# A change to a kernel

A Trainium2 kernel in Tile. Each change is traced through the code before it is run; then its result is given, and at the end why.

## The inputs

From the reference program:

~~~python
D_MODEL = 1024
BATCH = 1
SEQ = 512
DEPTH = 2
GRID_W = 64
CTX_LEN = 256
D_MIX = D_MODEL
POOL_WINDOWS = (2, 4, 8, 16)
D_POOL = D_MIX // 4
POOL_GROUP = D_POOL // len(POOL_WINDOWS)
SWA_HEADS = 4
SWA_KV_HEADS = 2
SWA_HEAD_DIM = 64
SWA_WINDOW = 128
BLOCK = 128
MLA_HEADS = 4
MLA_NOPE = 64
MLA_ROPE = 32
MLA_V = 64
MLA_Q_RANK = 256
MLA_KV_RANK = 128
SGU_HEADS = 4
SGU_WIDTH = D_MIX // 4
SGU_HEAD_DIM = SGU_WIDTH // SGU_HEADS
SGU_CHUNK = 128
D_FF = 4 * D_MODEL
ROPE_BASE = 10000.0
DN_ALPHA = (2 * DEPTH) ** 0.25
DN_BETA = (8 * DEPTH) ** -0.25
N_MOD = 6
EPS = 1e-6
W_POOL = D_POOL
W_SWA_Q = SWA_HEADS * SWA_HEAD_DIM
W_MLA_CQ = MLA_Q_RANK
W_SGU = 2 * SGU_WIDTH
W_SWA_KV = SWA_KV_HEADS * SWA_HEAD_DIM
W_MLA_CKV = MLA_KV_RANK
W_MLA_KR = MLA_ROPE
C_POOL = 0
C_SWA_Q = C_POOL + W_POOL
C_MLA_CQ = C_SWA_Q + W_SWA_Q
C_SGU = C_MLA_CQ + W_MLA_CQ
C_KV = C_SGU + W_SGU
C_SWA_K = C_KV
C_SWA_V = C_SWA_K + W_SWA_KV
C_MLA_CKV = C_SWA_V + W_SWA_KV
F32 = jnp.float32
def setup_inputs(seed: int = 0) -> dict:
    key = jax.random.key(seed)
    ks = jax.random.split(key, 32)
    L, D = DEPTH, D_MODEL
    def nrm(i, shape, s):
        return jax.random.normal(ks[i], shape, F32) * s
    gate_offset = jnp.repeat(jnp.array([0., 0., 1., 0., 0., 1.], F32), D)
    return {
        'x': nrm(0, (BATCH, SEQ, D), 1.0),
        'c': nrm(1, (BATCH, D), 1.0),
        'ctx': nrm(2, (BATCH, CTX_LEN, D), 1.0),
        'c_ctx': nrm(3, (D,), 1.0),
        'w_ada': nrm(4, (L, D, N_MOD * D), 0.25 * D ** -0.5),
        'b_ada': nrm(5, (L, N_MOD * D), 0.02) + gate_offset,
        'w_in': nrm(6, (L, D, D_IN), D ** -0.5),
        'pool_w': nrm(7, (L, len(POOL_WINDOWS), POOL_GROUP, POOL_GROUP), POOL_GROUP ** -0.5),
        'pool_scale': 1.0 + nrm(8, (L, D_POOL), 0.1),
        'swa_sink': nrm(9, (L, SWA_HEADS), 0.5),
        'mla_q_norm': 1.0 + nrm(10, (L, MLA_Q_RANK), 0.02),
        'mla_w_uq': nrm(11, (L, MLA_Q_RANK, MLA_HEADS * (MLA_NOPE + MLA_ROPE)), MLA_Q_RANK ** -0.5),
        'mla_kv_norm': 1.0 + nrm(12, (L, MLA_KV_RANK), 0.02),
        'mla_w_ukv': nrm(13, (L, MLA_KV_RANK, MLA_HEADS * (MLA_NOPE + MLA_V)), MLA_KV_RANK ** -0.5),
        'sgu_norm_g': 1.0 + nrm(14, (L, SGU_WIDTH), 0.02),
        'sgu_norm_b': nrm(15, (L, SGU_WIDTH), 0.02),
        'sgu_w': nrm(16, (L, SGU_HEADS, SGU_CHUNK, SGU_CHUNK), SGU_CHUNK ** -0.5),
        'sgu_b': 1.0 + nrm(17, (L, SGU_HEADS, SGU_CHUNK), 0.02),
        'w_out': nrm(18, (L, D_MIX, D), D_MIX ** -0.5 * DN_BETA),
        'ln1_g': 1.0 + nrm(19, (L, D), 0.02),
        'ln1_b': nrm(20, (L, D), 0.02),
        'w_ff1': nrm(21, (L, D, D_FF), D ** -0.5),
        'w_ff2': nrm(22, (L, D_FF, D), D_FF ** -0.5 * DN_BETA),
        'ln2_g': 1.0 + nrm(23, (L, D), 0.02),
        'ln2_b': nrm(24, (L, D), 0.02),
    }
def setup_inputs(seed=0):
    import zlib
    import numpy as np
    out = dict(_drawn_inputs(seed))
    spreads = {}
    factors = {'ctx': 3.365,
     'swa_sink': 35.816,
     'mla_q_norm': 8.0,
     'mla_kv_norm': 8.0,
     'sgu_norm_g': 8.0,
     'sgu_norm_b': 8.0,
     'sgu_b': 8.0}
    for name, (base, spread) in spreads.items():
        noise = np.random.default_rng([zlib.crc32(name.encode()), seed]).standard_normal(out[name].shape)
        drawn = base * np.exp(spread * noise) if base else spread * noise
        out[name] = __import__('jax').numpy.asarray(drawn.astype(out[name].dtype))
    for name, factor in factors.items():
        out[name] = (out[name] * factor).astype(out[name].dtype)
    return out
~~~

## The kernel

This version passes the check below. Parts that the changes do not touch are left out, as marked.

~~~python
import math
from contextlib import ExitStack
import numpy as np
import concourse.bass as bass
import concourse.tile as tile
from concourse import mybir
from concourse.masks import make_identity
F32 = mybir.dt.float32
F32R = mybir.dt.float32r
AF = mybir.ActivationFunctionType
ALU = mybir.AluOpType
AX = mybir.AxisListType
PSUM = bass.MemoryType.PSUM
DRAM = bass.MemoryType.DRAM
D = 1024
NL = 512
NC = 256
LT = NL // 128
CT = NC // 128
KT = D // 128
DEPTH = 2
DFF = 4096
EPS = 1e-6
ALPHA = (2 * DEPTH) ** 0.25
NEG = -1.0e30
SWA_SHUF = [i ^ 16 for i in range(32)]
MLA_SHUF = [i ^ 8 for i in range(32)]
N_RAW = 4
N_W = 8
N_Z = 18
N_T = 6
def _noSync():
    return mybir.DependencyInfo(mybir.DependencyClass.NoSync, mybir.DependencyReason.DATA)
class Trunk:
    def __init__(self, tc, ctx, A, out, dbg=None, stop=None):
        self.tc = tc
        self.nc = tc.nc
        self.A = A
# ... lines 39 to 42 left out
        self.pc = e(tc.tile_pool(name="pc", bufs=1))
        self.px = e(tc.tile_pool(name="px", bufs=6))
        self.pg = e(tc.tile_pool(name="pg", bufs=4))
        self.ph = e(tc.tile_pool(name="ph", bufs=16))
        self.pr = e(tc.tile_pool(name="pr", bufs=N_RAW))
        self.pw = e(tc.tile_pool(name="pw", bufs=N_W))
        self.pz = e(tc.tile_pool(name="pz", bufs=N_Z))
        self.pt = e(tc.tile_pool(name="pt", bufs=N_T))
        self.ps = e(tc.tile_pool(name="ps", bufs=4))
        self.pd = e(tc.tile_pool(name="pd", bufs=1, space=DRAM))
        self.pa = e(tc.tile_pool(name="pa", bufs=3, space=PSUM))
        self.pf = e(tc.tile_pool(name="pf", bufs=1, space=PSUM))
        self.p2 = e(tc.tile_pool(name="p2", bufs=2, space=PSUM))
    def nm(self, s):
        self.n += 1
        return f"{s}_{self.n}"
    def const(self, shape, dt, name):
        return self.pc.tile(shape, dt, name=name, tag=name)
    def X(self, shape, name):
        return self.px.tile(shape, F32, name=self.nm(name), tag="X")
    def G(self, shape, name):
        return self.pg.tile(shape, F32, name=self.nm(name), tag="G")
    def HL(self, name, dt=F32R):
        return self.ph.tile([128, NL], dt, name=self.nm(name), tag="HL")
    def HC(self, name, dt=F32R):
        return self.ph.tile([128, NC], dt, name=self.nm(name), tag="HC")
    def Z(self, name, dt=F32R):
        return self.pz.tile([128, NL + NC], dt, name=self.nm(name), tag="Z")
    def T(self, name, w=NL):
        return self.pt.tile([128, w], F32, name=self.nm(name), tag="T")
    def S1(self, name, w=1):
        return self.ps.tile([128, w], F32, name=self.nm(name), tag=name)
    def PA(self, name):
        return self.pa.tile([128, 512], F32, name=self.nm(name), tag="A")
    def PF(self, name):
        return self.pf.tile([128, 512], F32, name=self.nm(name), tag="F")
    def P2(self, name):
        return self.p2.tile([128, 1024], F32, name=self.nm(name), tag="S")
    def after(self, inst, prev):
        self.tc.add_manual_dep(inst.ins, prev.ins.name, _noSync(), reason="order")
    def mm(self, out, lhsT, rhs, start, stop):
        return self.nc.tensor.matmul(out, lhsT, rhs, start=start, stop=stop)
    def mm3(self, out, a, b, start, stop):
        i = self.mm(out, a[0], b[0], start, False)
        self.mm(out, a[0], b[1], False, False)
        self.last_mm = self.mm(out, a[1], b[0], False, stop)
        return i
    def split(self, hi, lo, src, scale=None):
        nc = self.nc
        if scale is None:
            nc.scalar.activation(out=hi, in_=src, func=AF.Copy)
            nc.vector.tensor_tensor(out=lo, in0=src, in1=hi.bitcast(F32), op=ALU.subtract)
        else:
            nc.scalar.activation(out=hi, in_=src, func=AF.Copy, scale=scale)
            nc.vector.scalar_tensor_tensor(
                out=lo, in0=src, scalar=scale, in1=hi.bitcast(F32), op0=ALU.mult, op1=ALU.subtract
            )
    def load_w(self, pieces, shape, name, gate=None):
        nc = self.nc
        raw = self.pr.tile(shape, F32, name=self.nm("raw" + name), tag="raw")
        for sl, src in pieces:
            nc.sync.dma_start(out=raw[sl], in_=src)
        hi = self.pw.tile(shape, F32R, name=self.nm("hi" + name), tag="W")
        lo = self.pw.tile(shape, F32R, name=self.nm("lo" + name), tag="W")
        i = nc.scalar.activation(out=hi, in_=raw, func=AF.Copy)
        if gate is not None:
            self.after(i, gate)
        nc.vector.tensor_tensor(out=lo, in0=raw, in1=hi.bitcast(F32), op=ALU.subtract)
        return hi, lo
    def rstd(self, out, var, scale=1.0):
        nc = self.nc
        v = self.S1("rv")
        nc.vector.tensor_scalar(out=v, in0=var, scalar1=scale, scalar2=EPS, op0=ALU.mult, op1=ALU.add)
        nc.gpsimd.tensor_tensor(out=out, in0=v, in1=self.mhalf, op=ALU.pow)
    def stats(self, src, chunks):
        nc = self.nc
        st = self.S1("bst", 6 * chunks)
        for i in range(chunks):
            nc.vector.bn_stats(out=st[:, 6 * i:6 * i + 6], in_=src(i))
        mv = self.S1("bmv", 2)
        nc.vector.bn_aggr(out=mv, in_=st)
        rs = self.S1("brs")
        self.rstd(rs, mv[:, 1:2])
        return mv[:, 0:1], rs
    def tr(self, out, in_, ident=None):
        return self.nc.tensor.transpose(out, in_, self.ident if ident is None else ident)
    def dump(self, name, ap):
        if name in self.dbg:
            self.nc.sync.dma_start(out=self.dbg[name], in_=ap)
    def setup(self):
        nc, A = self.nc, self.A
# ... lines 134 to 154 left out
    def setup_late(self):
        nc, A = self.nc, self.A
        self.identR = self.const([128, 128], F32R, "identR")
        nc.vector.tensor_copy(out=self.identR, in_=self.ident)
        mk = self.T("mk", 384)
        nc.sync.dma_start(out=mk, in_=A["mask"])
        self.mask = self.const([128, 384], F32R, "maskR")
        nc.vector.tensor_copy(out=self.mask, in_=mk)
    def ada(self, l, g, parts=((0, 1, 2, 3),), gates=None):
        nc, A = self.nc, self.A
        w = A["w_ada"][l].rearrange("(p k) n -> p k n", k=8)
        bsrc = A["b_ada"][l, 2048 * g:2048 * g + 2048].rearrange("(q j x) -> j q x", q=4, j=4)
        a = self.pc.tile([128, 4, 128], F32, name=self.nm("adaA"), tag="adaA", bufs=2)
        for part in parts:
            ps = self.PF("ada")
            for i, q in enumerate(part):
                c0 = 2048 * g + 512 * q
                for u in range(4):
                    wt = self.pr.tile([128, 2, 512], F32, name=self.nm("wada"), tag="raw")
# ... lines 174 to 186 left out
            bt = self.pr.tile([128, 4, 128], F32, name=self.nm("badab"), tag="raw")
# ... lines 188 to 199 left out
    def ada_cols(self, a, name, plus_one, parts=((0, 1, 2, 3),)):
        nc = self.nc
        mc = self.pc.tile([128, 16, 2], F32, name=self.nm(name), tag=name, bufs=2)
# ... lines 203 to 212 left out
    def gate_rows(self, a, half, streams):
        res = []
        for s in range(streams):
            d = self.pd.tile([1024], F32, name=self.nm("grow"), tag=self.nm("grow"))
            self.nc.sync.dma_start(
                out=d.rearrange("(q j x) -> j q x", q=2, j=4),
                in_=a[16 * s:16 * s + 97:32, 2 * half:2 * half + 2, :],
            )
            res.append(d)
        return res
    def ln_xn(self, x, dst, act=False):
        nc = self.nc
        m, rs = self.stats(lambda i: x[:, 512 * i:512 * i + 512], 2)
        if act:
            nb = self.S1("nmr")
            nc.vector.scalar_tensor_tensor(
                out=nb, in0=m, scalar=-1.0, in1=rs, op0=ALU.mult, op1=ALU.mult
            )
        for lo, hi, d in dst:
            if act:
                nc.scalar.activation(out=d, in_=x[:, lo:hi], func=AF.Identity, scale=rs, bias=nb)
            else:
                nc.vector.tensor_scalar(
                    out=d, in0=x[:, lo:hi], scalar1=m, scalar2=rs, op0=ALU.subtract, op1=ALU.mult
                )
    def affine_ln(self, x, g, b):
        nc = self.nc
        m, rs = self.stats(lambda i: x[:, 512 * i:512 * i + 512], 2)
        nc.vector.scalar_tensor_tensor(out=x, in0=x, scalar=m, in1=g, op0=ALU.subtract, op1=ALU.mult)
        nc.vector.scalar_tensor_tensor(out=x, in0=x, scalar=rs, in1=b, op0=ALU.mult, op1=ALU.add)
    def modT(self, xn, t0, t1, shift, scale, h, kts=range(KT)):
        nc = self.nc
        n = 128 * (t1 - t0)
        for kt in kts:
            pt = self.PA("hT")
            last = None
            for i in reversed(range(t0, t1)):
                j = self.tr(pt[:, 128 * (i - t0):128 * (i - t0) + 128], xn(i, kt))
                if last is not None:
                    self.after(j, last)
                last = j
            hi, lo = (t[:, 128 * t0:128 * t1] for t in h[kt])
            sc, sh = scale(kt), shift(kt)
            full = self.T("hfull")
            nc.scalar.activation(out=hi, in_=pt[:, :n], func=AF.Identity, scale=sc, bias=sh)
            nc.scalar.activation(out=full[:, :n], in_=pt[:, :n], func=AF.Identity, scale=sc, bias=sh)
            nc.vector.tensor_tensor(out=lo, in0=full[:, :n], in1=hi.bitcast(F32), op=ALU.subtract)
    def params(self, l):
        nc, A = self.nc, self.A
        dq = nc.scalar.dma_start
        P = {}
        def t(shape, name):
            return self.pc.tile(shape, F32, name=self.nm(name), tag=name)
        P["gq"] = t([128, 2], "gq")
        dq(out=P["gq"], in_=A["mla_q_norm"][l].rearrange("(k p) -> p k", p=128))
        nc.vector.tensor_scalar(
            out=P["gq"], in0=P["gq"], scalar1=96.0 ** -0.5, scalar2=None, op0=ALU.mult
        )
        P["gkv"] = t([128, 1], "gkv")
        dq(out=P["gkv"], in_=A["mla_kv_norm"][l].rearrange("(p o) -> p o", o=1))
        P["psc"] = t([128, 2], "psc")
        dq(out=P["psc"], in_=A["pool_scale"][l].rearrange("(k p) -> p k", p=128))
        P["sink"] = t([128, 4], "sink")
        dq(out=P["sink"], in_=A["swa_sink"][l].partition_broadcast(128))
        P["sgb"] = t([128, 2, 256], "sgb")
        dq(out=P["sgb"][:, 0, :], in_=A["sgu_norm_g"][l].partition_broadcast(128))
        dq(out=P["sgb"][:, 1, :], in_=A["sgu_norm_b"][l].partition_broadcast(128))
        P["bs"] = t([128, 2, 128], "bs")
        for h in range(4):
            r = 64 * (h % 2)
            dq(out=P["bs"][r:r + 64, h // 2, :], in_=A["sgu_b"][l, h].partition_broadcast(64))
        P["pw"] = t([128, 2, 128], "pw")
        nc.vector.memset(P["pw"], 0.0)
        for g in range(4):
            r = 64 * (g % 2)
            dq(out=P["pw"][r:r + 64, g // 2, r:r + 64], in_=A["pool_w"][l, g])
        P["swa_t"] = self.G([128, 2, 512], "swat")
        dq(out=P["swa_t"], in_=A["rope"][0])
        P["mla_t"] = self.G([128, 2, 512], "mlat")
        dq(out=P["mla_t"], in_=A["rope"][1])
        return P
    def rope(self, x, p0, p1, tab, shuf):
        nc = self.nc
        sh = self.T("rsh")
        nc.vector.stream_shuffle(sh[p0:p1, :NL], x[p0:p1, :NL], shuf)
        nc.vector.tensor_tensor(out=sh[p0:p1, :NL], in0=sh[p0:p1, :NL], in1=tab[p0:p1, 1, :], op=ALU.mult)
        nc.vector.tensor_tensor(out=x[p0:p1, :NL], in0=x[p0:p1, :NL], in1=tab[p0:p1, 0, :], op=ALU.mult)
        nc.vector.tensor_tensor(out=x[p0:p1, :NL], in0=x[p0:p1, :NL], in1=sh[p0:p1, :NL], op=ALU.add)
    def proj_T(self, l, hL, hC, c0, nf, evict, ctx_too, name):
        A = self.A
        w = A["w_in"][l].rearrange("(k p) n -> p k n", p=128)
        ku = 8 // nf
        big = self.P2(name)
# ... lines 306 to 310 left out
        for u in range(nf):
            W = self.load_w(
                [((slice(None),), w[:, ku * u:ku * u + ku, c0:c0 + 128 * nf])], [128, ku, 128 * nf], name
            )
            for f in range(nf):
                st = [[W[i][:, k, 128 * f:128 * f + 128] for i in range(2)] for k in range(ku)]
                for k in range(ku):
                    kt = ku * u + k
                    self.mm3(pl[f], st[k], hL[kt], kt == 0, kt == 7)
                if ctx_too:
                    for k in range(ku):
                        kt = ku * u + k
                        self.mm3(pc[f], st[k], hC[kt], kt == 0, kt == 7)
        for f in range(nf):
            evict(f, pl[f], pc[f] if ctx_too else None)
    def proj_tok(self, l, tiles, cols, ku, evict, name):
        A = self.A
        w = A["w_in"][l].rearrange("(k p) n -> p k n", p=128)
        n = sum(b - a for a, b in cols)
        outs = []
        for i in range(0, LT, 2):
            t = self.P2(name)
            outs += [t[:, 512 * j:512 * j + n] for j in range(2)]
        outs += [self.PA(name)[:, :n] for _ in range(len(tiles) - LT)]
        k0 = 0
        while k0 < 8:
            kn = min(ku, 8 - k0)
            pieces, o = [], 0
            for a, b in cols:
                pieces.append(((slice(None), slice(None), slice(o, o + b - a)), w[:, k0:k0 + kn, a:b]))
                o += b - a
            W = self.load_w(pieces, [128, kn, n], name)
            for (h, i), ps in zip(tiles, outs):
                for k in range(kn):
                    kt = k0 + k
                    s = [h[kt][j][:, 128 * i:128 * i + 128] for j in range(2)]
                    self.mm3(ps, s, [W[j][:, k, :] for j in range(2)], kt == 0, kt == 7)
            k0 += kn
        for j, ps in enumerate(outs):
            evict(j, ps)
    def softmax(self, S, lo, hi, keep):
        nc = self.nc
        nm = self.S1("nmax")
        nc.vector.tensor_reduce(out=nm, in_=S[:, lo:hi], axis=AX.X, op=ALU.max, negate=True)
        self.np = getattr(self, "np", 0) + 1
        if self.np % 3:
            p = self.pw.tile([128, 1024], F32, name=self.nm("p"), tag="W")
        else:
            p = self.G([128, 1024], "p")
        den = self.S1("den")
        self.last_exp = nc.scalar.activation(
            out=p[:, :hi - lo], in_=S[:, lo:hi], func=AF.Exp, bias=nm, accum_out=den
        )
        rec = self.S1("rec")
        nc.vector.reciprocal(out=rec, in_=den)
        nc.gpsimd.tensor_scalar(
            out=p[:, :keep], in0=p[:, :keep], scalar1=rec, scalar2=1.0, op0=ALU.mult, op1=ALU.mult
        )
        return p
# ... lines 370 to 384 left out
    def pv(self, O, pTs, vs, q0):
        nb = len(vs[0])
        for b in range(nb):
            for j in range(2):
                self.last_pv = self.mm(
                    O[64 * j:64 * j + 64, q0:q0 + 128], vs[j][b], pTs[j][:, 128 * b:128 * b + 128],
                    b == 0, b == nb - 1,
                )
    def mixers(self, l, P, hL, hC):
        nc, A = self.nc, self.A
        full = l == 0
        self.qk = []
        tl = [(hL, i) for i in range(LT)]
        tcx = [(hC, i) for i in range(CT)]
        yL, yC = [None] * KT, [None] * KT
        CQ = [self.X([128, 4, 256], "cqL"), self.X([128, 2, 256], "cqC") if full else None]
        VG = [self.G([128, 4, 256], "vgL"), self.G([128, 2, 256], "vgC") if full else None]
        junk = self.const_junk()
        def ev_b(j, ps):
            s, i = (0, j) if j < LT else (1, j - LT)
            ss, rs = self.S1("ssq"), self.S1("rsq")
            nc.scalar.activation(out=junk, in_=ps[:, 0:256], func=AF.Square, accum_out=ss)
# ... lines 407 to 409 left out
            nc.vector.tensor_scalar(
                out=CQ[s][:, i, :], in0=ps[:, 0:256], scalar1=rs, scalar2=None, op0=ALU.mult
            )
            m, r = self.stats(lambda _: v, 1)
            nc.vector.tensor_scalar(out=v, in0=v, scalar1=m, scalar2=r, op0=ALU.subtract, op1=ALU.mult)
            nc.gpsimd.tensor_tensor(out=v, in0=v, in1=P["sgb"][:, 0, :], op=ALU.mult)
            nc.gpsimd.tensor_tensor(out=v, in0=v, in1=P["sgb"][:, 1, :], op=ALU.add)
        self.proj_tok(l, tl + (tcx if full else []), [(512, 768), (1024, 1280)], 2, ev_b, "wb")
        U = [self.Z("u", F32) for _ in range(2)]
        def ev_u(f, pl, pc):
            nc.scalar.activation(out=U[f][:, :NL], in_=pl, func=AF.Gelu)
            if full:
                nc.scalar.activation(out=U[f][:, NL:], in_=pc, func=AF.Gelu)
        self.proj_T(l, hL, hC, 768, 2, ev_u, full, "wu")
        V = self.X([128, 6, 128], "v")
        CKV = self.X([128, 6, 160], "ckv")
        def ev_a(j, ps):
            nc.scalar.activation(out=V[:, j, :], in_=ps[:, 0:128], func=AF.Copy)
            ss, rs = self.S1("ssk"), self.S1("rsk")
            nc.scalar.activation(out=junk[:, :128], in_=ps[:, 128:256], func=AF.Square, accum_out=ss)
            self.rstd(rs, ss, 1.0 / 128)
            nc.vector.tensor_copy(out=CKV[:, j, 128:160], in_=ps[:, 256:288])
            nc.vector.tensor_scalar(
                out=CKV[:, j, 0:128], in0=ps[:, 128:256], scalar1=rs, scalar2=None, op0=ALU.mult
            )
        self.proj_tok(l, tl + tcx, [(1408, 1696)], 3, ev_a, "wa")
        KH = [self.Z("kh") for _ in range(2)]
        KL = [self.Z("kl") for _ in range(2)]
        def k_split(src, g, a, b):
            r = 64 * g
            o = 64 - r
            nc.scalar.activation(out=KH[g][r:r + 64, a:b], in_=src[r:r + 64], func=AF.Copy)
            nc.scalar.activation(out=KH[g][o:o + 64, a:b], in_=src[r:r + 64], func=AF.Copy)
            for d in (r, o):
                nc.vector.tensor_tensor(
                    out=KL[g][d:d + 64, a:b], in0=src[r:r + 64],
                    in1=KH[g][r:r + 64, a:b].bitcast(F32), op=ALU.subtract,
                )
        def ev_k(f, pl, pc):
            kf = self.T("kf")
            nc.scalar.activation(out=kf, in_=pl, func=AF.Copy)
            self.rope(kf, 0, 128, P["swa_t"], SWA_SHUF)
            for g in range(2):
                k_split(kf, g, 0, NL)
                k_split(pc, g, NL, NL + NC)
        self.proj_T(l, hL, hC, 1280, 1, ev_k, True, "wk")
        QS = [self.Z("qs") for _ in range(4)]
        def q_split(src, h, a, b, scale):
            r = 64 * (h % 2)
            o = 64 - r
            hi = QS[h][r:r + 64, a:b]
            nc.scalar.activation(out=hi, in_=src[r:r + 64], func=AF.Copy, scale=scale)
            nc.vector.scalar_tensor_tensor(
                out=QS[h][o:o + 64, a:b], in0=src[r:r + 64], scalar=scale, in1=hi.bitcast(F32),
                op0=ALU.mult, op1=ALU.subtract,
            )
        def ev_q(f, pl, pc):
            qf = self.T("qf")
            nc.scalar.activation(out=qf, in_=pl, func=AF.Copy)
            self.rope(qf, 0, 128, P["swa_t"], SWA_SHUF)
            for j in range(2):
                q_split(qf, 2 * f + j, 0, NL, 0.125)
                if full:
                    q_split(pc, 2 * f + j, NL, NL + NC, 0.125)
# ... lines 474 to 500 left out
        Wk = self.load_w([((slice(None),), A["mla_w_ukv"][l])], [128, 512], "ukv")
        VM = [self.X([128, 4, 256], "vmL"), self.X([128, 2, 256], "vmC")]
# ... lines 503 to 512 left out
        def mla_q(h, gate):
            QH, QL = self.Z("qh"), self.Z("ql")
# ... lines 515 to 536 left out
        def mla_k(h):
            Kh, Kl = self.Z("mkh"), self.Z("mkl")
            for a, b in ((0, NL), (NL, NL + NC)):
                pk = self.PA("uk")
                self.mm3(
                    pk[0:64, :b - a], [Wk[j][:, 128 * h:128 * h + 64] for j in range(2)],
                    [ckT[j][:, a:b] for j in range(2)], True, True,
                )
                self.split(Kh[0:64, a:b], Kl[0:64, a:b], pk[0:64, :b - a])
            self.split(Kh[64:96, :], Kl[64:96, :], krf[64:96, :])
            return Kh, Kl
        def mla_prep(hs, gate):
            q = [mla_q(h, gate) for h in hs]
            return list(zip(q, [mla_k(h) for h in hs]))
        first_qk = [None]
        def out_pair(O, n, ft, stream):
            if stream == 0:
                hi, lo = self.HL("yh"), self.HL("yl")
                yL[ft] = (hi, lo)
            else:
                hi, lo = self.HC("yh"), self.HC("yl")
                yC[ft] = (hi, lo)
            self.split(hi, lo, O[:, :n])
        def swa_pair(g):
            sc = P["sink"]
            O = self.PA("oswa")
            for i in range(LT):
# ... lines 564 to 568 left out
                for j in range(2):
                    h = 2 * g + j
                    S = self.P2("s")
# ... lines 572 to 586 left out
            if full:
                O = self.PA("oswc")
                for i in range(CT):
                    pTs = []
                    for j in range(2):
                        h = 2 * g + j
                        S = self.P2("sc")
# ... lines 594 to 602 left out
        def mla_pair(pr, QK):
            O = self.PA("omla")
            for i in range(LT):
                pTs, vs = [], []
                for j in range(2):
                    h = 2 * pr + j
                    (q, k) = QK[j]
                    S = self.P2("sm")
# ... lines 611 to 623 left out
            if full:
                O = self.PA("omlc")
                for i in range(CT):
                    pTs, vs = [], []
                    for j in range(2):
                        h = 2 * pr + j
                        (q, k) = QK[j]
                        S = self.P2("smc")
# ... lines 632 to 650 left out
    def const_junk(self):
        if not hasattr(self, "_junk"):
            self._junk = self.const([128, 256], mybir.dt.bfloat16, "junk")
        return self._junk
    def pool(self, l, P, hL, hC, yL, yC, full):
        nc, A = self.nc, self.A
        eng = nc.gpsimd
        jobs = []
        def ev(f, pl, pc):
            for stream, ps, n, c0 in ((0, pl, NL, 0), (1, pc, NC, NL)):
                if ps is None:
                    continue
                xp = self.pt.tile([128, NL + 16], F32, name=self.nm("xp"), tag="T")
# ... lines 664 to 670 left out
                a = self.pt.tile([128, NL + 16], F32, name=self.nm("pa"), tag="T")
                b = self.pt.tile([128, NL + 16], F32, name=self.nm("pb"), tag="T")
# ... lines 673 to 689 left out
        def finish():
            for f, stream, n, d in jobs:
                pp = self.PA("pl")
                self.mm(pp[:, :n], P["pw"][:, f, :], d, True, True)
                if stream == 0:
                    y = (self.HL("yh"), self.HL("yl"))
                    yL[f] = y
                else:
                    y = (self.HC("yh"), self.HC("yl"))
                    yC[f] = y
                self.split(y[0], y[1], pp[:, :n], P["psc"][:, f:f + 1])
        return finish
    def sgu(self, l, P, U, VG, yL, yC, full):
        nc, A = self.nc, self.A
        ws = self.T("ws")
# ... lines 705 to 707 left out
        pt = self.PA("wsT")
# ... lines 709 to 712 left out
        for stream, nt in ((0, LT), (1, CT)) if full else ((0, LT),):
            n = 128 * nt
            for f in range(2):
# ... lines 716 to 737 left out
                self.split(y[0], y[1], t[:, :n])
    def out_proj(self, l, yL, yC, x, xc, gl, gc, gate_inst):
        nc, A = self.nc, self.A
        w = A["w_out"][l].rearrange("(k p) n -> p k n", p=128)
        order = [6, 0, 2, 4]
        for n in range(2):
            Ws = [
                self.load_w([((slice(None),), w[:, k:k + 2, 512 * n:512 * n + 512])], [128, 2, 512], "wo",
                            self.last_exp if n == 0 else None)
                for k in order
            ]
            tiles = [(yL, i, x[i], gl) for i in range(LT)]
            if xc is not None:
                tiles += [(yC, i, xc[i], gc) for i in range(CT)]
            for y, i, xt, g in tiles:
                ps = self.PA("wo")
                first = None
                for u, k0 in enumerate(order):
                    for k in range(2):
                        s = [y[k0 + k][j][:, 128 * i:128 * i + 128] for j in range(2)]
                        f = self.mm3(ps, s, [Ws[u][j][:, k, :] for j in range(2)], u == 0 and k == 0,
                                     u == 3 and k == 1)
                        first = first or f
                if n == 0:
                    self.after(first, gate_inst)
                t = self.T("wot")
                sl = slice(512 * n, 512 * n + 512)
                nc.vector.tensor_tensor(out=t, in0=ps, in1=g[:, sl], op=ALU.mult)
                nc.gpsimd.tensor_tensor(out=xt[:, sl], in0=xt[:, sl], in1=t, op=ALU.add)
    def ffn(self, l, hL, hC, x, xc, gl, gc, done):
        nc, A = self.nc, self.A
        w1 = A["w_ff1"][l].rearrange("(k p) n -> p k n", p=128)
        w2 = A["w_ff2"][l].rearrange("(f p) n -> p f n", p=128)
        NCH = DFF // 512
        full = hC is not None
        def ff1(c):
            fs = []
            for f in range(4 * c, 4 * c + 4):
                W = self.load_w([((slice(None),), w1[:, :, 128 * f:128 * f + 128])], [128, 8, 128], "w1")
                ps = self.P2("ff1")
                Wk = [[W[j][:, k, :] for j in range(2)] for k in range(KT)]
                r = self.T("relu", 768)
                n = NL + NC if full else NL
                if c == 0:
                    parts = [(ps[:, 0:256], hL, 0), (ps[:, 512:768], hL, 256)]
                    views = [(r[:, :NL].rearrange("p (b x) -> p b x", b=2),
                              ps.rearrange("p (b x) -> p b x", b=2)[:, :, 0:256])]
                    if full:
                        pc = self.PA("ff1c")[:, :NC]
                        parts.append((pc, hC, 0))
                        views.append((r[:, NL:n], pc))
                else:
                    parts = [(ps[:, :NL], hL, 0)] + ([(ps[:, NL:n], hC, 0)] if full else [])
                    views = [(r[:, :n], ps[:, :n])]
                for o, h, t0 in parts:
                    t1 = t0 + o.shape[-1]
                    for k in range(KT):
                        self.mm3(o, Wk[k], [t[:, t0:t1] for t in h[k]], k == 0, k == 7)
                for o, i in views:
                    nc.scalar.activation(out=o, in_=i, func=AF.Relu)
                hi, lo = self.Z("fh"), self.Z("fl")
                nc.scalar.activation(out=hi[:, :n], in_=r[:, :n], func=AF.Square)
                nc.vector.tensor_tensor(out=r[:, :n], in0=r[:, :n], in1=r[:, :n], op=ALU.mult)
                nc.vector.tensor_tensor(
                    out=lo[:, :n], in0=r[:, :n], in1=hi[:, :n].bitcast(F32), op=ALU.subtract
                )
                fs.append((hi, lo))
            return fs
        tiles = [(128 * i, x[i], gl) for i in range(LT)]
        if full:
            tiles += [(NL + 128 * i, xc[i], gc) for i in range(CT)]
        def ff2_w(c, n):
            return [
                self.load_w(
                    [((slice(None),), w2[:, 4 * c + 2 * u:4 * c + 2 * u + 2, 512 * n:512 * n + 512])],
                    [128, 2, 512], "w2",
                )
                for u in range(2)
            ]
        def ff2_tile(fs, Ws, n, tile_, last):
            t0, xt, g = tile_
            sl = slice(512 * n, 512 * n + 512)
            ps = self.PA("ff2")
            for u in range(2):
                for k in range(2):
                    s = [fs[2 * u + k][j][:, t0:t0 + 128] for j in range(2)]
                    self.mm3(ps, s, [Ws[u][j][:, k, :] for j in range(2)], u == 0 and k == 0,
                             u == 1 and k == 1)
            t = self.T("fft")
            nc.vector.tensor_tensor(out=t, in0=ps, in1=g[:, sl], op=ALU.mult)
            eng = nc.gpsimd if last else nc.vector
            eng.tensor_tensor(out=xt[:, sl], in0=xt[:, sl], in1=t, op=ALU.add)
        def ff2(c, fs):
            if c < NCH - 1:
                for n in range(2):
                    Ws = ff2_w(c, n)
                    for tl in tiles:
                        ff2_tile(fs, Ws, n, tl, False)
            else:
                Ws = [ff2_w(c, n) for n in range(2)]
                for j, tl in enumerate(tiles):
                    for n in range(2):
                        ff2_tile(fs, Ws[n], n, tl, True)
                    done(j)
        cur = ff1(0)
        for c in range(NCH):
            nxt = ff1(c + 1) if c + 1 < NCH else None
            ff2(c, cur)
            cur = nxt
    def bcast_rows(self, src, name):
        t = self.G([128, 1024], name)
        i = self.nc.scalar.dma_start(out=t, in_=src.partition_broadcast(128))
        self.tc.keep_in_program_order(i)
        return t
    def run(self):
        nc, A = self.nc, self.A
        self.setup()
        x = [self.X([128, 1024], "x") for _ in range(LT)]
        xc = [self.X([128, 1024], "xc") for _ in range(CT)]
# ... lines 857 to 860 left out
        mc = [self.ada_cols(a, "mc0", (1,), halves), None, None]
        for i in range(CT):
            nc.sync.dma_start(out=xc[i], in_=A["ctx"][0, 128 * i:128 * i + 128, :])
        xs = self.pd.tile([NL, D], F32, name="xs")
        for t in x + xc:
            self.ln_xn(t, [(0, 1024, t)])
        def col(m, b, s):
            return lambda kt: m[:, b + kt, s:s + 1]
        def hl():
            return [(self.HL("hh"), self.HL("hl")) for _ in range(KT)]
        def hc():
            return [(self.HC("hh"), self.HC("hl")) for _ in range(KT)]
        hL, hC = hl(), hc()
        for kts in (range(0, 4), range(4, 8)):
            self.modT(lambda i, kt: x[i][:, 128 * kt:128 * kt + 128], 0, LT, col(mc[0], 0, 0),
                      col(mc[0], 8, 0), hL, kts)
        self.modT(lambda i, kt: xc[i][:, 128 * kt:128 * kt + 128], 0, CT, col(mc[0], 0, 1),
                  col(mc[0], 8, 1), hC)
        self.setup_late()
        for l in range(DEPTH):
            last = l == DEPTH - 1
            P = self.params(l)
            yL, yC = self.mixers(l, P, hL, hC)
            gate_inst = self.last_pv
            ns = 1 if last else 2
            nu = 32 if last else 48
            gates = [self.qk[i * len(self.qk) // nu] for i in range(nu)]
            a1 = self.ada(l, 1, gates=gates)
            mc[1] = self.ada_cols(a1, "mc1", ())
            gr1 = self.gate_rows(a1, 0, ns)
            a2 = self.ada(l, 2, gates=gates)
# ... lines 892 to 906 left out
            for t in x + (xc or []):
                nc.gpsimd.tensor_scalar(out=t, in0=t, scalar1=ALPHA, scalar2=1.0, op0=ALU.mult, op1=ALU.mult)
            gl = self.bcast_rows(gr1[0], "gate")
            gc = None if last else self.bcast_rows(gr1[1], "gate")
            g1, b1 = self.bcast_rows(A["ln1_g"][l], "ln1g"), self.bcast_rows(A["ln1_b"][l], "ln1b")
            self.out_proj(l, yL, yC, x, xc, gl, gc, gate_inst)
            def norm1(t):
                self.affine_ln(t, g1, b1)
                a, b = self.T("xn"), self.T("xn")
                self.ln_xn(t, [(0, 512, a), (512, 1024, b)], True)
                nc.gpsimd.tensor_scalar(out=t, in0=t, scalar1=ALPHA, scalar2=1.0, op0=ALU.mult, op1=ALU.mult)
                return a, b
            hL, hC = hl(), None
            for t0 in (0, 2):
                xn = {i: norm1(x[i]) for i in range(t0, t0 + 2)}
                self.modT(lambda i, kt: xn[i][kt // 4][:, 128 * (kt % 4):128 * (kt % 4) + 128], t0, t0 + 2,
                          col(mc[1], 8, 0), col(mc[2], 0, 0), hL)
            if not last:
                hC = hc()
                xn = {i: norm1(xc[i]) for i in range(CT)}
                self.modT(lambda i, kt: xn[i][kt // 4][:, 128 * (kt % 4):128 * (kt % 4) + 128], 0, CT,
                          col(mc[1], 8, 1), col(mc[2], 0, 1), hC)
            gl = self.bcast_rows(gr2[0], "gate")
            gc = None if last else self.bcast_rows(gr2[1], "gate")
            g2, b2 = self.bcast_rows(A["ln2_g"][l], "ln2g"), self.bcast_rows(A["ln2_b"][l], "ln2b")
            hLn, hCn = (None, None) if last else (hl(), hc())
            def done(j):
                t = x[j] if j < LT else xc[j - LT]
                self.affine_ln(t, g2, b2)
                if last:
                    nc.sync.dma_start(out=self.out[128 * j:128 * j + 128, :], in_=t)
                    return
                if j < LT:
                    nc.sync.dma_start(out=xs[128 * j:128 * j + 128, :], in_=t)
                self.ln_xn(t, [(0, 1024, t)], True)
                if j in (1, 3):
                    self.modT(lambda i, kt: x[i][:, 128 * kt:128 * kt + 128], j - 1, j + 1, col(mc0, 0, 0),
                              col(mc0, 8, 0), hLn)
                if j == LT + CT - 1:
                    self.modT(lambda i, kt: xc[i][:, 128 * kt:128 * kt + 128], 0, CT, col(mc0, 0, 1),
                              col(mc0, 8, 1), hCn)
            self.ffn(l, hL, hC, x, xc, gl, gc, done)
            hL, hC = hLn, hCn
def _rope_tables():
    t = np.arange(NL)
    row = (t // 64).astype(np.float32)
    col = (t % 64).astype(np.float32)
    out = np.zeros((2, 128, 2, NL), np.float32)
    for k, d_rot in ((0, 64), (1, 32)):
        d_ax = d_rot // 2
        half = d_ax // 2
        inv = (np.float32(10000.0) ** (-np.arange(0, d_ax, 2, dtype=np.float32) / np.float32(d_ax))).astype(np.float32)
        for p in range(128):
            d = p % d_rot
            pos = row if d < d_ax else col
            e = d % d_ax
            ang = (pos * inv[e % half]).astype(np.float32).astype(np.float64)
            out[k, p, 0] = np.cos(ang)
            out[k, p, 1] = np.sin(ang) * (-1.0 if e < half else 1.0)
    return out
def _mask():
    i = np.arange(128)[:, None]
    j = np.arange(128)[None, :]
    m = np.zeros((128, 384), np.float32)
    m[:, 0:128] = np.where(j >= i, 0.0, NEG)
    m[:, 256:384] = np.where(j <= i, 0.0, NEG)
    return m
def _rcnt():
    out = np.zeros((2, 128, NL + NC), np.float32)
    for f in range(2):
        for g in range(2):
            w = (2, 4, 8, 16)[2 * f + g]
            for n, c0 in ((NL, 0), (NC, NL)):
                t = np.arange(n)
                cnt = np.clip(t + w // 2, 0, n) - np.clip(t - w // 2, 0, n)
                out[f, 64 * g:64 * g + 64, c0:c0 + n] = (1.0 / cnt.astype(np.float32))[None]
    return out
_INS = ['x', 'c', 'ctx', 'c_ctx', 'w_ada', 'b_ada', 'w_in', 'pool_w', 'pool_scale', 'swa_sink',
        'mla_q_norm', 'mla_w_uq', 'mla_kv_norm', 'mla_w_ukv', 'sgu_norm_g', 'sgu_norm_b',
        'sgu_w', 'sgu_b', 'w_out', 'ln1_g', 'ln1_b', 'w_ff1', 'w_ff2', 'ln2_g', 'ln2_b']
def kernel(**inputs):
# ... lines 988 to 990 left out
    arrays, A = {}, {}
# ... lines 992 to 995 left out
    for name, a in data.items():
        arrays[f"in_{name}"] = a
        A[name] = nc.dram_tensor(f"in_{name}", a.shape, mybir.dt.from_np(a.dtype), kind="ExternalInput").ap()
    out = nc.dram_tensor("out_0", (NL, D), F32, kind="ExternalOutput").ap()
# ... lines 1000 to 1005 left out
~~~

## The check

Each version is built for the chip and then run in the instruction-level simulator with its race detector on. The run must end, and the outputs must be finite and agree with the reference within bounds. A version can fail by a data race, a semaphore race, a deadlock, NaN or inf, wrong values, a read of memory that it has not written, or a refusal by the build. The simulator fills memory that was never written with NaN and refuses most reads of bytes that still belong to an earlier tile. Tile gives a tile its slot at its first write; tiles of one tag take their slots in the order in which the code first writes them, while other ready work may be reordered; a deadlock over slots is found when the kernel is built.

## Change 1, to the kernel above

~~~diff
--- before.py
+++ after.py
@@ -323,31 +323,33 @@
                         self.mm3(pc[f], st[k], hC[kt], kt == 0, kt == 7)
         for f in range(nf):
             evict(f, pl[f], pc[f] if ctx_too else None)
-    def proj_tok(self, l, tiles, cols, ku, evict, name):
+    def proj_tok(self, l, groups, cols, ku, evict, name):
         A = self.A
         w = A["w_in"][l].rearrange("(k p) n -> p k n", p=128)
         n = sum(b - a for a, b in cols)
-        outs = []
-        for i in range(0, LT, 2):
-            t = self.P2(name)
-            outs += [t[:, 512 * j:512 * j + n] for j in range(2)]
-        outs += [self.PA(name)[:, :n] for _ in range(len(tiles) - LT)]
-        k0 = 0
-        while k0 < 8:
-            kn = min(ku, 8 - k0)
+        Ws = []
+        for k0 in range(0, KT, ku):
+            kn = min(ku, KT - k0)
             pieces, o = [], 0
             for a, b in cols:
                 pieces.append(((slice(None), slice(None), slice(o, o + b - a)), w[:, k0:k0 + kn, a:b]))
                 o += b - a
             W = self.load_w(pieces, [128, kn, n], name)
-            for (h, i), ps in zip(tiles, outs):
-                for k in range(kn):
-                    kt = k0 + k
-                    s = [h[kt][j][:, 128 * i:128 * i + 128] for j in range(2)]
-                    self.mm3(ps, s, [W[j][:, k, :] for j in range(2)], kt == 0, kt == 7)
-            k0 += kn
-        for j, ps in enumerate(outs):
-            evict(j, ps)
+            Ws += [[W[j][:, k, :] for j in range(2)] for k in range(kn)]
+        for prep, tiles in groups:
+            if prep is not None:
+                prep()
+            big = self.P2(name) if len(tiles) > 1 else None
+            outs = []
+            for x, (h, i, j) in enumerate(tiles):
+                ps = (big[:, 512 * x:512 * x + n] if len(tiles) > 1 else self.PA(name)[:, :n])
+                outs.append(ps)
+            for kt in range(KT):
+                for (h, i, j), ps in zip(tiles, outs):
+                    s = [t[:, 128 * i:128 * i + 128] for t in h[kt]]
+                    self.mm3(ps, s, Ws[kt], kt == 0, kt == KT - 1)
+            for (h, i, j), ps in zip(tiles, outs):
+                evict(j, ps)
     def softmax(self, S, lo, hi, keep):
         nc = self.nc
         nm = self.S1("nmax")
@@ -390,12 +392,11 @@
                     O[64 * j:64 * j + 64, q0:q0 + 128], vs[j][b], pTs[j][:, 128 * b:128 * b + 128],
                     b == 0, b == nb - 1,
                 )
-    def mixers(self, l, P, hL, hC):
+    def mixers(self, l, P, hL, hC, preps):
         nc, A = self.nc, self.A
         full = l == 0
         self.qk = []
-        tl = [(hL, i) for i in range(LT)]
-        tcx = [(hC, i) for i in range(CT)]
+        gr = [[(hL, 0, 0), (hL, 1, 1)], [(hL, 2, 2), (hL, 3, 3)], [(hC, 0, 4), (hC, 1, 5)]]
         yL, yC = [None] * KT, [None] * KT
         CQ = [self.X([128, 4, 256], "cqL"), self.X([128, 2, 256], "cqC") if full else None]
         VG = [self.G([128, 4, 256], "vgL"), self.G([128, 2, 256], "vgC") if full else None]
@@ -414,7 +415,10 @@
             nc.vector.tensor_scalar(out=v, in0=v, scalar1=m, scalar2=r, op0=ALU.subtract, op1=ALU.mult)
             nc.gpsimd.tensor_tensor(out=v, in0=v, in1=P["sgb"][:, 0, :], op=ALU.mult)
             nc.gpsimd.tensor_tensor(out=v, in0=v, in1=P["sgb"][:, 1, :], op=ALU.add)
-        self.proj_tok(l, tl + (tcx if full else []), [(512, 768), (1024, 1280)], 2, ev_b, "wb")
+        gb = list(zip(preps, gr))
+        self.proj_tok(l, gb if full else gb[:2], [(512, 768), (1024, 1280)], 2, ev_b, "wb")
+        if not full:
+            preps[2]()
         U = [self.Z("u", F32) for _ in range(2)]
         def ev_u(f, pl, pc):
             nc.scalar.activation(out=U[f][:, :NL], in_=pl, func=AF.Gelu)
@@ -432,7 +436,7 @@
             nc.vector.tensor_scalar(
                 out=CKV[:, j, 0:128], in0=ps[:, 128:256], scalar1=rs, scalar2=None, op0=ALU.mult
             )
-        self.proj_tok(l, tl + tcx, [(1408, 1696)], 3, ev_a, "wa")
+        self.proj_tok(l, [(None, g) for g in gr], [(1408, 1696)], 3, ev_a, "wa")
         KH = [self.Z("kh") for _ in range(2)]
         KL = [self.Z("kl") for _ in range(2)]
         def k_split(src, g, a, b):
@@ -764,44 +768,65 @@
                 sl = slice(512 * n, 512 * n + 512)
                 nc.vector.tensor_tensor(out=t, in0=ps, in1=g[:, sl], op=ALU.mult)
                 nc.gpsimd.tensor_tensor(out=xt[:, sl], in0=xt[:, sl], in1=t, op=ALU.add)
-    def ffn(self, l, hL, hC, x, xc, gl, gc, done):
+    def ffn(self, l, hL, hC, x, xc, gl, gc, mod2, done):
         nc, A = self.nc, self.A
         w1 = A["w_ff1"][l].rearrange("(k p) n -> p k n", p=128)
         w2 = A["w_ff2"][l].rearrange("(f p) n -> p f n", p=128)
         NCH = DFF // 512
         full = hC is not None
+        def ff1_w(f):
+            W = self.load_w([((slice(None),), w1[:, :, 128 * f:128 * f + 128])], [128, 8, 128], "w1")
+            return [[W[j][:, k, :] for j in range(2)] for k in range(KT)]
+        def ff1_mm(o, h, t0, W):
+            t1 = t0 + o.shape[-1]
+            for k in range(KT):
+                self.mm3(o, W[k], [t[:, t0:t1] for t in h[k]], k == 0, k == KT - 1)
+        def ff1_out(views):
+            r = self.T("relu", 768)
+            n = max(b for (a, b), _ in views)
+            for (a, b), i in views:
+                o = r[:, a:b]
+                if len(i.shape) == 3:
+                    o = o.rearrange("p (b x) -> p b x", b=2)
+                nc.scalar.activation(out=o, in_=i, func=AF.Relu)
+            hi, lo = self.Z("fh"), self.Z("fl")
+            nc.scalar.activation(out=hi[:, :n], in_=r[:, :n], func=AF.Square)
+            nc.vector.tensor_tensor(out=r[:, :n], in0=r[:, :n], in1=r[:, :n], op=ALU.mult)
+            nc.vector.tensor_tensor(out=lo[:, :n], in0=r[:, :n], in1=hi[:, :n].bitcast(F32), op=ALU.subtract)
+            return hi, lo
         def ff1(c):
             fs = []
             for f in range(4 * c, 4 * c + 4):
-                W = self.load_w([((slice(None),), w1[:, :, 128 * f:128 * f + 128])], [128, 8, 128], "w1")
+                W = ff1_w(f)
                 ps = self.P2("ff1")
-                Wk = [[W[j][:, k, :] for j in range(2)] for k in range(KT)]
-                r = self.T("relu", 768)
+                ff1_mm(ps[:, :NL], hL, 0, W)
+                if full:
+                    ff1_mm(ps[:, NL:NL + NC], hC, 0, W)
                 n = NL + NC if full else NL
-                if c == 0:
-                    parts = [(ps[:, 0:256], hL, 0), (ps[:, 512:768], hL, 256)]
-                    views = [(r[:, :NL].rearrange("p (b x) -> p b x", b=2),
-                              ps.rearrange("p (b x) -> p b x", b=2)[:, :, 0:256])]
-                    if full:
-                        pc = self.PA("ff1c")[:, :NC]
-                        parts.append((pc, hC, 0))
-                        views.append((r[:, NL:n], pc))
-                else:
-                    parts = [(ps[:, :NL], hL, 0)] + ([(ps[:, NL:n], hC, 0)] if full else [])
-                    views = [(r[:, :n], ps[:, :n])]
-                for o, h, t0 in parts:
-                    t1 = t0 + o.shape[-1]
-                    for k in range(KT):
-                        self.mm3(o, Wk[k], [t[:, t0:t1] for t in h[k]], k == 0, k == 7)
-                for o, i in views:
-                    nc.scalar.activation(out=o, in_=i, func=AF.Relu)
-                hi, lo = self.Z("fh"), self.Z("fl")
-                nc.scalar.activation(out=hi[:, :n], in_=r[:, :n], func=AF.Square)
-                nc.vector.tensor_tensor(out=r[:, :n], in0=r[:, :n], in1=r[:, :n], op=ALU.mult)
-                nc.vector.tensor_tensor(
-                    out=lo[:, :n], in0=r[:, :n], in1=hi[:, :n].bitcast(F32), op=ALU.subtract
-                )
-                fs.append((hi, lo))
+                fs.append(ff1_out([((0, n), ps[:, :n])]))
+            return fs
+        def ff1_first():
+            fs = []
+            mod2(0, 2, 0)
+            Ws = [ff1_w(f) for f in range(2)]
+            pss = [self.P2("ff1") for _ in range(2)]
+            for f in range(2):
+                ff1_mm(pss[f][:, 0:256], hL, 0, Ws[f])
+            mod2(2, 4, 0)
+            for f in range(4):
+                if f >= 2:
+                    Ws.append(ff1_w(f))
+                    pss.append(self.P2("ff1"))
+                    ff1_mm(pss[f][:, 0:256], hL, 0, Ws[f])
+                ff1_mm(pss[f][:, 512:768], hL, 256, Ws[f])
+                views = [((0, NL), pss[f].rearrange("p (b x) -> p b x", b=2)[:, :, 0:256])]
+                if full:
+                    if f == 0:
+                        mod2(0, CT, 1)
+                    pc = self.PA("ff1c")[:, :NC]
+                    ff1_mm(pc, hC, 0, Ws[f])
+                    views.append(((NL, NL + NC), pc))
+                fs.append(ff1_out(views))
             return fs
         tiles = [(128 * i, x[i], gl) for i in range(LT)]
         if full:
@@ -839,7 +864,7 @@
                     for n in range(2):
                         ff2_tile(fs, Ws[n], n, tl, True)
                     done(j)
-        cur = ff1(0)
+        cur = ff1_first()
         for c in range(NCH):
             nxt = ff1(c + 1) if c + 1 < NCH else None
             ff2(c, cur)
@@ -877,10 +902,11 @@
         self.modT(lambda i, kt: xc[i][:, 128 * kt:128 * kt + 128], 0, CT, col(mc[0], 0, 1),
                   col(mc[0], 8, 1), hC)
         self.setup_late()
+        preps = [None] * 3
         for l in range(DEPTH):
             last = l == DEPTH - 1
             P = self.params(l)
-            yL, yC = self.mixers(l, P, hL, hC)
+            yL, yC = self.mixers(l, P, hL, hC, preps)
             gate_inst = self.last_pv
             ns = 1 if last else 2
             nu = 32 if last else 48
@@ -916,16 +942,12 @@
                 self.ln_xn(t, [(0, 512, a), (512, 1024, b)], True)
                 nc.gpsimd.tensor_scalar(out=t, in0=t, scalar1=ALPHA, scalar2=1.0, op0=ALU.mult, op1=ALU.mult)
                 return a, b
-            hL, hC = hl(), None
-            for t0 in (0, 2):
-                xn = {i: norm1(x[i]) for i in range(t0, t0 + 2)}
-                self.modT(lambda i, kt: xn[i][kt // 4][:, 128 * (kt % 4):128 * (kt % 4) + 128], t0, t0 + 2,
-                          col(mc[1], 8, 0), col(mc[2], 0, 0), hL)
-            if not last:
-                hC = hc()
-                xn = {i: norm1(xc[i]) for i in range(CT)}
-                self.modT(lambda i, kt: xn[i][kt // 4][:, 128 * (kt % 4):128 * (kt % 4) + 128], 0, CT,
-                          col(mc[1], 8, 1), col(mc[2], 0, 1), hC)
+            hL, hC = hl(), None if last else hc()
+            xn = [norm1(t) for t in x + (xc or [])]
+            def mod2(t0, t1, s):
+                o = LT * s
+                self.modT(lambda i, kt: xn[o + i][kt // 4][:, 128 * (kt % 4):128 * (kt % 4) + 128], t0, t1,
+                          col(mc[1], 8, s), col(mc[2], 0, s), hC if s else hL)
             gl = self.bcast_rows(gr2[0], "gate")
             gc = None if last else self.bcast_rows(gr2[1], "gate")
             g2, b2 = self.bcast_rows(A["ln2_g"][l], "ln2g"), self.bcast_rows(A["ln2_b"][l], "ln2b")
@@ -939,13 +961,12 @@
                 if j < LT:
                     nc.sync.dma_start(out=xs[128 * j:128 * j + 128, :], in_=t)
                 self.ln_xn(t, [(0, 1024, t)], True)
-                if j in (1, 3):
-                    self.modT(lambda i, kt: x[i][:, 128 * kt:128 * kt + 128], j - 1, j + 1, col(mc0, 0, 0),
-                              col(mc0, 8, 0), hLn)
-                if j == LT + CT - 1:
-                    self.modT(lambda i, kt: xc[i][:, 128 * kt:128 * kt + 128], 0, CT, col(mc0, 0, 1),
-                              col(mc0, 8, 1), hCn)
-            self.ffn(l, hL, hC, x, xc, gl, gc, done)
+            def mod1(t0, t1, s):
+                src = xc if s else x
+                self.modT(lambda i, kt: src[i][:, 128 * kt:128 * kt + 128], t0, t1, col(mc0, 0, s),
+                          col(mc0, 8, s), hCn if s else hLn)
+            preps = [lambda: mod1(0, 2, 0), lambda: mod1(2, 4, 0), lambda: mod1(0, CT, 1)]
+            self.ffn(l, hL, hC, x, xc, gl, gc, mod2, done)
             hL, hC = hLn, hCn
 def _rope_tables():
     t = np.arange(NL)
~~~

### Trace

1. The hunks in order.
 - `proj_tok`: all weight pieces are loaded first into `Ws` (tags "raw", "W"). Then each group runs its `prep`, one `P2` tile [128,1024] (tag "S", 2 slots), 24 matmuls per output, and the evictions.
 - `mixers`: new argument `preps`; groups `gr` of (h, i, j), two token tiles each; `preps[2]()` when not full; `proj_tok` for "wa" called with `None` preps.
 - `ffn`: new argument `mod2`; `ff1_w`, `ff1_mm`, `ff1_out`; `ff1_first` interleaves `mod2` with the ff1 matmuls (tags "W", "S", "A", "T", "Z").
 - `run`, attention side: `preps = [None] * 3`.
 - `run`, norm1 side: `xn = [norm1(t) for t in x + (xc or [])]` for all tiles at once, and `mod2` defined but called inside `ffn` (tag "T", 6 slots; tags "HL", "HC").
 - `run`, done side: `modT` leaves `done` and becomes `mod1`, called from the next layer's `mixers`.

2. `proj_tok` slots. For "wb", ku=2 gives k0 = 0, 2, 4, 6, so four `load_w` calls make 8 tiles of tag "W"; `N_W = 8`. The raws are 4 and each is released after its own hi/lo. For "wa", ku=3 gives kn = 3, 3, 2: 6 tiles of "W". `Ws` receives one entry per k, 8 in all, matching `Ws[kt]` for kt 0..7. Nothing inside the groups writes another "W" tile, so eight live ones fit.

3. PSUM in `proj_tok`. A group has two tiles: columns 0..n and 512..512+n of `big`, with n = 512 or 288. 512 fp32 is 2 KiB, so each output has its own bank, and two groups of `start` and accumulate never share one. Each output gets start at kt=0 and stop at kt=7. Evicted j is 0..5 from the triple, as `ev_b` and `ev_a` expect. In layer 1, `gb[:2]` leaves out the context group, as before.

4. Is the moved `mod1` reading bytes that were taken over? In layer 1 the CQ tile takes an X slot at its first write, in `ev_b` of group 0. X has 6 slots, held by 4 x and 2 xc. `preps[0]` has by then emitted its `modT` on x[0], x[1], so the oldest x slot can be released once those transposes and the `xs` store end. `preps[2]` runs before `V` and `CKV` are written. The closures read `hLn`, `mc0` and `x` when called, in `mixers`, before any reassignment in the next iteration. Part of `run` between is left out; the printed lines show no clash here. hLn's first write needs the old hL released, and its last readers are the ff1 matmuls of the last chunk, emitted earlier.

5. `ff1_first` slots. `Ws` for f=0,1 hold 4 "W" tiles, f=2 makes 6, f=3 makes 8: fits. `pss` 0 and 1 take both "S" slots; pss[2] is first written after `ff1_out` of f=0, so its slot is free. Bank 0 gets 0:256 and bank 1 gets 512:768; each has its own start group. The `ff1_out` views cover (0,512) and (512,768), so n is 512 or 768, equal to the former n. `views[0]` has a 3-D input and the output is rearranged to match.

6. Tag "T" around norm1. The pool is `tile_pool(name="pt", bufs=N_T)` with `N_T = 6`, and the diff leaves it alone. `norm1` has `a, b = self.T("xn"), self.T("xn")`, each written by `ln_xn`. Before, the loop ran `norm1` for two tiles (4 "T" tiles), then `modT`, which needs one `self.T("hfull")` per kt: 4 + 2 slots. Now `xn = [norm1(t) for t in x + (xc or [])]` in layer 0 runs over 4 + 2 = 6 tensors: 12 "T" tiles, every one first written before any `mod2` is emitted.

7. Who frees the first one? The "wot" tiles before are each released by the GpSimd add, so at best all 6 slots are free. T1..T6 are a and b of x[0], x[1], x[2]. T7 is a of x[3]; it needs one of T1..T6 released. T1 (x[0] a) is read by `xn[o + i][kt // 4]` for kt = 0..3 in `mod2(0, 2, 0)`. T2 is read for kt = 4..7. T3 and T4 have the same pattern for x[1]. T5 and T6 wait for `mod2(2, 4, 0)`. Thus no slot comes back before the transposes of kt = 3 have run.

8. Can those transposes run early, ahead of T7's write? They are on another engine and other ready work may be reordered, so the question is whether they become ready. Each kt takes a `PA("hT")`, `bufs=3`.
 - kt=0, 1, 2: three "A" slots, transposes run, and `hi` of kt=0 can be written.
 - The second evacuation of each, `nc.scalar.activation(out=full[:, :n], ...)`, is the first write of an `hfull` tile of tag "T". In code order that tile is number 13, behind T7..T12.
 - The PSUM tile of kt=0 is released only after that activation.
 - kt=3 needs a fourth "A" slot, so it needs the PSUM tile of kt=0 back.

9. The cycle closes. T7's write waits for T1's release (or T3's). T1 and T3 are released after the kt=3 transposes. Those wait for an "A" slot from kt=0. That waits for the activation into `hfull` (T13). T13 takes its slot only after T7..T12 by tag order, and all six slots are held anyway. No outside writer can help: T2 and T4 need kt=4..7, later still. Did an earlier "A" user loosen it? `out_proj` tiles release their own slots, but the pool never holds more than 3, so kt=3 is blocked regardless of schedule.

10. Would layer 1 escape? There `xc` contributes nothing, leaving 4 tensors and 8 "T" tiles, still above 6; the same ring forms. Layer 0 meets it first.

11. Remaining places. `mod2(0, CT, 1)` indexes `xn[4 + i]`, correct with o = LT. The shift and scale columns are the former ones (`mc[1]` at 8, `mc[2]` at 0), and `hC if s else hL` matches. Values would be unchanged if the program could be scheduled.

12. Weighing. Weight slots, PSUM banks and the moved `mod1` show no fault on the printed lines. The fault of steps 6 to 9 is certain on every schedule: "xn" tiles hold all six slots, none comes back before the kt=3 transposes have run, and those wait for an `hfull` tile that stands behind all twelve "xn" tiles in the same tag. Since slots are allotted when the kernel is built, the forecast is that the build reports a deadlock at the seventh "xn" tile of layer 0.

Verdict before the run: it deadlocks (chance of passing: 3 in 100).

### Result

The version deadlocked.

~~~text
DeadlockException: Deadlock detected!
Tile hT_1043_4470 (needed by I-4471, InstMatmult from kernel.py::128) is waiting for a slot of tag 'A' of pool 'pa' (bufs=3); all of that tag's slots are held by hT_1037_4449, hT_1039_4456, hT_1041_4463.
Tile ff1_1104_4799 (needed by I-4800, InstMatmult from kernel.py::84) is waiting for a slot of tag 'S' of pool 'p2' (bufs=2); all of that tag's slots are held by ff1_1059_4517, ff1_1060_4518.
Tile xn_972_4339 (needed by I-4352, InstActivation from kernel.py::233) is waiting for a slot of tag 'T' of pool 'pt' (bufs=6); all of that tag's slots are held by xn_939_4258, xn_940_4259, xn_950_4285, xn_951_4286, xn_961_4312, xn_962_4313.
Tile hiw1_1118_4971 (needed by I-4973, InstActivation from kernel.py::107) is waiting for a slot of tag 'W' of pool 'pw' (bufs=8); all of that tag's slots are held by hiw1_1054_4507, hiw1_1057_4513, hiw1_1102_4795, hiw1_1110_4883, low1_1055_4508, low1_1058_4514, low1_1103_4796, low1_1111_4884.
Tile raww2_1145_5217 (needed by I-5218, InstDMACopy from kernel.py::104) is waiting for a slot of tag 'raw' of pool 'pr' (bufs=4); all of that tag's slots are held by raww1_1117_4969, raww1_1124_5031, raww1_1131_5093, raww1_1138_5155.
If the tiles on a line above must be live at the same time, raise bufs= for their tag or give some of them another tag.
  line 1021, in kernel: with tile.TileContext(nc, schedule_with_timeline_sim=True) as tc:
~~~

## Trying a fix

Steps 6 to 9 found it: xn_972 is the seventh "xn" tile, and the six from xn_939 to xn_962 hold tag T. hT_1043 is the kt=3 transpose behind three held A slots. The S, W and raw lines follow. The repair must bound live "xn" tiles to four.

~~~diff
--- before.py
+++ after.py
@@ -938,5 +938,4 @@
             self.out_proj(l, yL, yC, x, xc, gl, gc, gate_inst)
             def norm1(t):
-                self.affine_ln(t, g1, b1)
                 a, b = self.T("xn"), self.T("xn")
                 self.ln_xn(t, [(0, 512, a), (512, 1024, b)], True)
@@ -944,8 +943,10 @@
                 return a, b
             hL, hC = hl(), None if last else hc()
-            xn = [norm1(t) for t in x + (xc or [])]
+            for t in x + (xc or []):
+                self.affine_ln(t, g1, b1)
             def mod2(t0, t1, s):
-                o = LT * s
-                self.modT(lambda i, kt: xn[o + i][kt // 4][:, 128 * (kt % 4):128 * (kt % 4) + 128], t0, t1,
+                src = xc if s else x
+                xn = {i: norm1(src[i]) for i in range(t0, t1)}
+                self.modT(lambda i, kt: xn[i][kt // 4][:, 128 * (kt % 4):128 * (kt % 4) + 128], t0, t1,
                           col(mc[1], 8, s), col(mc[2], 0, s), hC if s else hL)
             gl = self.bcast_rows(gr2[0], "gate")
~~~

Each `mod2` now writes four "xn" tiles and reads them at once, leaving two T slots for `hfull`. `affine_ln` stays ahead of the second broadcasts, so `g1` and `b1` free their G slots before `g2` and `b2` need them. The ALPHA scaling still precedes every `ff2` addition. No space is added. The moved `mod1` has not yet been scheduled, and left-out lines around the x tiles remain the main risk. Chance of passing: 87 in 100.

The patched version passed the check.

The pass confirms that bounding each batch breaks the ring and that the moved `mod1` schedules; the patched version was not run on a chip. "The repair must bound live "xn" tiles to four" is too strong: five of six 'T' slots would still leave one for `hfull`, and another tag with room also serves. The patch cures the fault and gives up part of the change: only `affine_ln` stays batched. The forecast's risk about left-out lines was a guess.

## Why change 1 failed

Tiles of one tag take slots in the order of their first writes, so a tile cannot get one if the release of every slot waits for work that needs a scratch tile later in that tag. Here the transposes that read the first "xn" tiles need PSUM slots that only the writes of the later `hfull` tiles give back. The rule rests on Tile's first-write order and the code's counts. Before the change, each `modT` stood right after the `norm1` calls of two tensors: four "xn" tiles, two 'T' slots left for `hfull`, and every slot's release ahead of the next pair's first write.

On a chip. The build stops while the instructions are being ordered, so no program exists and nothing reaches a chip.

The trace in hindsight. The forecast was right, and steps 6 to 9 decided it. Step 10's layer 1 ring was not reached by the failing build, since layer 0 already has one. Step 4 leans on left-out lines of `run`; the failing result does not settle it, though the patched version keeps that code and passes, as it does with the code of steps 2, 3 and 5. The trace named no second fault, and the patched version's run showed none.

To carry over. When a change produces all tiles of a tag before their consumers instead of in small groups, count the tiles first written ahead of the first release against `bufs`. Include the consumer's own scratch tile of that tag and the PSUM slots that wait on it.
